# A change to a kernel

A Trainium2 kernel in raw Bass. Each change is traced through the code before it is run; then its result is given, and at the end why.

## The inputs

From the reference program:

~~~python
D_MODEL = 2048
BATCH = 1
SEQ = 512
DEPTH = 1
CHUNK = 64
Q_BLOCK = 128
D_MIX = D_MODEL
FOX_WIDTH = D_MIX // 2
GLA_WIDTH = D_MIX - FOX_WIDTH
FOX_HEAD_DIM = 128
FOX_HEADS = FOX_WIDTH // FOX_HEAD_DIM
GLA_HEADS = 4
GLA_DV = GLA_WIDTH // GLA_HEADS
GLA_DK = GLA_DV // 2
GLA_KEY_WIDTH = GLA_HEADS * GLA_DK
GLA_GATE_RANK = 16
GLA_GATE_TEMP = 16.0
D_FF = 4 * D_MODEL
N_MOD = 6
EPS = 1e-6
IN_SIZES = (FOX_WIDTH, FOX_WIDTH, FOX_WIDTH, FOX_HEADS,
            GLA_KEY_WIDTH, GLA_KEY_WIDTH, GLA_WIDTH, GLA_GATE_RANK, GLA_WIDTH)
IN_OFFSETS = tuple(int(o) for o in np.cumsum(IN_SIZES)[:-1])
D_IN_PROJ = int(sum(IN_SIZES))
kernel_name = "hymba_fox_gla_sandwich_adaln_block"
_drawn_inputs = setup_inputs
def setup_inputs(seed: int = 0) -> dict:
    key = jax.random.key(seed)
    ks = jax.random.split(key, 20)
    nrm = lambda k, shape, s: jax.random.normal(k, shape, jnp.float32) * s
    gain = lambda k, shape: 1.0 + nrm(k, shape, 0.02)
    L = DEPTH
    return {
        "x": nrm(ks[0], (BATCH, SEQ, D_MODEL), 1.0),
        "c": nrm(ks[1], (BATCH, D_MODEL), 1.0),
        "w_ada": nrm(ks[2], (L, D_MODEL, N_MOD * D_MODEL), 0.5 * D_MODEL ** -0.5),
        "b_ada": nrm(ks[3], (L, N_MOD * D_MODEL), 0.02),
        "g_pre_mix": gain(ks[4], (L, D_MODEL)),
        "g_post_mix": gain(ks[5], (L, D_MODEL)),
        "w_in": nrm(ks[6], (L, D_MODEL, D_IN_PROJ), D_MODEL ** -0.5),
        "b_fgate": 2.0 + nrm(ks[7], (L, FOX_HEADS), 0.1),
        "w_gla_a2": nrm(ks[8], (L, GLA_GATE_RANK, GLA_KEY_WIDTH), GLA_GATE_RANK ** -0.5),
        "b_gla_a2": nrm(ks[9], (L, GLA_KEY_WIDTH), 0.02),
        "g_fox_out": gain(ks[10], (L, FOX_HEADS, FOX_HEAD_DIM)),
        "g_gla_out": gain(ks[11], (L, GLA_HEADS, GLA_DV)),
        "w_out": nrm(ks[12], (L, D_MIX, D_MODEL), D_MIX ** -0.5),
        "g_pre_mlp": gain(ks[13], (L, D_MODEL)),
        "g_post_mlp": gain(ks[14], (L, D_MODEL)),
        "w_mlp_in": nrm(ks[15], (L, D_MODEL, D_FF), D_MODEL ** -0.5),
        "w_mlp_out": nrm(ks[16], (L, D_FF, D_MODEL), D_FF ** -0.5),
    }
def setup_inputs(seed=0):
    import zlib
    import numpy as np
    out = dict(_drawn_inputs(seed))
    spreads = {}
    factors = {'g_pre_mix': 6.624,
     'g_post_mix': 21.421,
     'b_fgate': 6.149,
     'b_gla_a2': 8.0,
     'g_fox_out': 200.0,
     'g_gla_out': 70.855,
     'g_pre_mlp': 84.828,
     'g_post_mlp': 106.097}
    for name, (base, spread) in spreads.items():
        noise = np.random.default_rng([zlib.crc32(name.encode()), seed]).standard_normal(out[name].shape)
        drawn = base * np.exp(spread * noise) if base else spread * noise
        out[name] = __import__('jax').numpy.asarray(drawn.astype(out[name].dtype))
    for name, factor in factors.items():
        out[name] = (out[name] * factor).astype(out[name].dtype)
    return out
~~~

## The kernel

This version passes the check below. Parts that the changes do not touch are left out, as marked.

~~~python
from contextlib import ExitStack
import numpy as np
import concourse.bass as bass
from concourse import mybir
F32 = mybir.dt.float32
F32R = mybir.dt.float32r
ALU = mybir.AluOpType
ACT = mybir.ActivationFunctionType
AX_X = mybir.AxisListType.X
P = 128
KIB = 1024
def build_block(nc, x, c, w_ada, b_ada, g_pre_mix, g_post_mix, w_in, b_fgate, w_gla_a2, b_gla_a2,
                g_fox_out, g_gla_out, w_out, g_pre_mlp, g_post_mlp, w_mlp_in, w_mlp_out, out):
    _, SEQ, D = x.shape
    KT = D // P
    TB = SEQ // P
    FOX_HEADS, FOX_DIM = g_fox_out.shape[1:]
    GLA_HEADS, GLA_DV = g_gla_out.shape[1:]
    RANK, GLA_KEYS = w_gla_a2.shape[1:]
    GLA_DK = GLA_KEYS // GLA_HEADS
# ... lines 21 to 23 left out
    CHUNK = 64
# ... lines 25 to 38 left out
    QA, QB, KA, KB, VA, VB = range(6)
# ... lines 40 to 43 left out
    CG = D // 512
    FBLK = 512
    FBS = D_FF // FBLK
# ... lines 47 to 72 left out
    with ExitStack() as ctx:
        base = 16512
        R_A = base
# ... lines 76 to 80 left out
        R_GG = R_AD + 16 * KIB
# ... lines 82 to 97 left out
        y_t1 = at("y_t1", [P, 2, 4, 512], R_A + 16 * KIB)
        y_t2 = at("y_t2", [P, 2, 4, 512], R_A + 32 * KIB)
# ... lines 100 to 158 left out
        gg = at("gg", [P, D], R_GG)
# ... lines 160 to 170 left out
        ident = small("ident", [P, P])
# ... lines 172 to 182 left out
        GATE_ROWS = (0, 32, 64)
# ... lines 184 to 189 left out
        neg_half = small("neg_half", [P, 16])
        ss = small("ss", [P, 16])
        ms = small("ms", [P, 16])
        rstd = small("rstd", [P, 16])
# ... lines 194 to 204 left out
        x1_dram = nc.dram_tensor("x1_scratch", (SEQ, D), F32, kind="Internal").ap()
        x1_t = x1_dram.rearrange("(t p) d -> p t d", p=P)
        hid_dram = nc.dram_tensor("hid_scratch", (FBS - 2, P, 14, 2 * HALF), F32, kind="Internal").ap()
        def sem(name):
            return ctx.enter_context(nc.semaphore(name))
# ... lines 210 to 307 left out
        xn2_dve = sem("xn2_dve")
# ... lines 309 to 319 left out
        t_pool = sem("t_pool")
        t_seam = sem("t_seam")
        v_hi = sem("v_hi")
        v_lo = sem("v_lo")
        v_used = sem("v_used")
        y_init = sem("y_init")
        ev_x = sem("ev_x")
        ev_w = sem("ev_w")
# ... lines 328 to 336 stand in the diff
        o_row = sem("o_row")
        def arrived_group(r, mm):
            return 16 * GROUP_DMAS * (r * (MM_G // 2) + mm // 2 + 1)
        def arrived_out(cg, mm):
            return RAW_OUT + 16 * (cg * (MM_O // 2) + mm // 2 + 1)
# ... lines 342 to 347 left out
        UNITS = FBS
        unit_at = [(q, dc, q) for q in range(UNITS // 2 - 2) for dc in range(2)]
        unit_at += [(6, 0, 6), (7, 0, 7), (7, 1, 7), (6, 1, 8)]
        PAIR_OF = [0, 1, 2, 3, 4, 5, 6, 7, 6]
        SETS = len(PAIR_OF)
# ... lines 353 to 358 stand in the diff
            order = [(7 * u + i, h) for i in range(7) for h in range(2)]
            if u == 0:
                order[0:6] = [(i, h) for h in range(2) for i in range(3)]
            halves += order
        half_at = {nh: i for i, nh in enumerate(halves)}
        def product_end(n):
            return half_at[n, 1] + 1
# ... lines 366 to 368 left out
        for u in range(UNITS):
            q = raw_at[u]
            raw_at.append((q[NEXT], q[B22], q[B11], q[B12], q[B21]))
        def raw_of(u, p):
            if p == P6:
                return v_sum
            return v_raw[raw_at[u][{P1: B11, P3: B22, P2: B21, P7: B12, P5: B11, P4: B21}[p]]]
        raw_uses = [[(u, role) for u in range(UNITS + 1) for role in range(4) if raw_at[u][role] == s]
# ... lines 377 to 393 left out
        def psum_of(u, p):
            if p == P2 and u == 0:
                return Q
            return {P1: X, P2: X, P3: W, P6: Y, P5: Y, P7: Q, P4: Q}[p]
        diag = v_sum[:, 0, 0:P]
        def out_psum(cg):
            return pair[(X, W)[cg // 2]][:, cg % 2, :]
        def quarters(dc):
            return y_t1[:, :, dc, :], y_t1[:, :, 2 + dc, :], y_t2[:, :, dc, :], y_t2[:, :, 2 + dc, :]
        PIECES = [(slice(h * HALF, (h + 1) * HALF), k) for h in range(2) for k in range(KT // 2)]
        PIECES += [(slice(0, SEQ), k) for k in range(KT // 2, KT)]
# ... lines 405 to 419 left out
        def halves_of(i, part):
            return 3 * i + part + 1
# ... lines 422 to 435 left out
        def _(sp):
# ... lines 437 to 439 left out
            def load_fox(r, mm, wait=True):
# ... lines 441 to 443 left out
                for k in range(2):
                    src = w_in_t[:, 2 * mm + k, 0:3 * FOX_WIDTH].rearrange("p (s n) -> p s n", s=3)
                    to = dst[:, k, :].rearrange("p (s n) -> p s n", s=3)
                    for part in (slice(0, 2), slice(2, 3)):
                        sp.dma_start(to[:, part, :], src[:, part, bass.ds(r * 2 * P, 2 * P)])\
                            .then_inc(w_in_s[mm % 2], 16)
            def load_gla(h, mm):
                slot_free((FOX_GROUPS + h) * MM_G + mm)
                dst = group_view(w_raw[mm % 2])
                k = slice(2 * mm, 2 * mm + 2)
# ... lines 454 to 481 left out
            def load_m2(u, role):
                dst = v_raw[raw_at[u][role]]
                f_half, d_half = ((0, 0), (1, 0), (1, 1), (0, 1))[role]
                col = d_half * (D // 2) + unit_at[u][1] * 512
# ... lines 486 to 494 left out
            def load_x1(role):
                t = ROLE_OF_T.index(role)
                s = raw_at[UNITS][role]
# ... lines 498 to 502 left out
            def load_f(f, i):
                sp.wait_ge(am_used, f * F_ITEMS + (F_USED + i - 1))
                for part, col in enumerate((SCALE_F, SHIFT_F)):
                    sp.dma_start(af_item[i % 2][:, :, part, :],
                                 w_ada_t[:, 2 * i:2 * i + 2, bass.ds(f * 512 + col, 512)]).then_inc(am_in[i % 2], 16)
            def load_g(h, i):
                sp.wait_ge(am_used, h * G_ITEMS + (G_USED + i - 1))
                for part in range(2):
                    k = 4 * i + 2 * part
# ... lines 512 to 641 left out
            for u in range(UNITS):
# ... lines 643 to 646 left out
                def next_operand(i):
                    sp.wait_ge(v_used, product_end(n + i))
                    load_hidden(7 * group + 8 + i)
                if u:
                    sp.wait_ge(v_lo, product_end(n - 7 + P4))
                load_next(u + 1, B11)
                if first and group < SETS - 1:
                    if u:
                        sp.wait_ge(v_used, product_end(n - 7 + P4))
# ... lines 656 to 658 left out
                sp.wait_ge(v_lo, product_end(n + P3))
                sp.wait_ge(t_dve, 2 * u + 2)
                sp.wait_ge(t_pool, 2 * u + 1)
# ... lines 662 to 665 left out
                sp.wait_ge(v_lo, product_end(n + P7))
# ... lines 667 to 669 left out
                sp.wait_ge(v_lo, product_end(n + P5))
# ... lines 671 to 674 left out
            def store_half(t, half, done, count):
                sp.wait_ge(done, count)
                row = v_raw[raw_at[UNITS][ROLE_OF_T[t]]]
                sp.dma_start(out_t[:, t, half * D // 2:(half + 1) * D // 2], row[:, half, :]).then_inc(out_done, 16)
# ... lines 679 to 694 left out
        def _(pe):
# ... lines 696 to 791 left out
            def fox_out_transpose(f, j):
                pe.wait_ge(fox_norm, 8 * f + j + 1)
                return pe.transpose(BB[:, P:2 * P], f_o[:, :], ident[:, :])
            def gla_slot(s, h, last_head=False):
# ... lines 796 to 803 left out
                if s in (1, 3):
                    if s == 3:
                        pe.wait_ge(gla_v_tok, 2 * h + 1)
                    for t in range(TB):
                        last = pe.transpose(BB[:, t * P:t * P + P], grp[:, GV0 + s // 2, t * P:t * P + P], ident[:, :])
                    last.then_inc(gla_v_tr, 1)
                if s == 8:
                    pe.wait_ge(gla_kd, h + 1)
                    for t in range(TB):
                        last = pe.transpose(BA[:, t * P:t * P + P], g_e[:, t * P:t * P + P], ident[:, :])
                    last.then_inc(gla_k_tr, 1)
                if s in (10, 13):
# ... lines 816 to 819 left out
                    for n in range(4):
                        t, rows = (n + 4 * (s == 13)) // 2, slice(CHUNK * (n % 2), CHUNK * (n % 2) + CHUNK)
                        last = pe.matmul((BA, BB)[n % 2][:, (n // 2) * GLA_DV:(n // 2 + 1) * GLA_DV],
                                         kd_tok[rows, t, :], gv_tok[rows, t, :], start=True, stop=True)
                    last.then_inc(gla_u, 1)
                if s in (16, 17):
                    if s == 16:
                        pe.wait_ge(gla_state, 2 * h + 2)
                    for n in range(4):
                        ch = n + 4 * (s == 17)
                        rows = slice(CHUNK * (n % 2), CHUNK * (n % 2) + CHUNK)
                        last = pe.matmul((BA, BB)[s - 16][rows, (n // 2) * GLA_DV:(n // 2 + 1) * GLA_DV],
# ... lines 832 to 834 left out
                if s in (23, 24):
# ... lines 836 to 838 left out
                    for t in range(TB):
                        last = pe.transpose((BA, BB)[half][:, t * P:t * P + P],
                                            g_o[:, t, half * P:half * P + P], ident[:, :])
# ... lines 842 to 847 left out
            pe.transpose(BB[:, 0:KT], rows_c[:, :], ident[0:KT, 0:KT]).then_inc(c_steps, 1)
            pe.wait_ge(rows_in, 16 * 9)
            pe.transpose(bank[5][:, 0:6 * KT], rows_a[:, :], ident[0:6 * KT, 0:6 * KT])
            pe.transpose(bank[5][:, 128:148], rows_b[:, :], ident[0:20, 0:20]).then_inc(rows_steps, 1)
            for k in range(KT):
# ... lines 853 to 857 left out
                for t in range(TB):
                    last = pe.transpose(bank[k % TILES][:, t * P:t * P + P], x_raw[:, t, k * P:k * P + P], ident[:, :])
# ... lines 860 to 870 left out
            for _ in range(WARM_FILL):
                pe.transpose(BB[:, 0:P], ident[:, :], ident[:, :])
# ... lines 873 to 923 left out
            def first_fox_slot(s):
                if s == 0:
                    pe.wait_ge(fz_steps, CUM_READY)
                    for t in range(TB):
                        last = pe.transpose(BA[:, t * FOX_HEADS:(t + 1) * FOX_HEADS],
                                            f_z[32:40, t * P:t * P + P], ident[32:40, 32:40])
# ... lines 930 to 940 left out
            def x1_transpose(n):
                cols, k = PIECES[n]
                if n < 4:
                    pe.wait_ge(y_mul, (CG - 1) * TB + n + 1)
                else:
                    pe.wait_ge(mod_tmp, KT + n - 3)
# ... lines 947 to 957 stand in the diff
            TRANSPOSES_AT = {0: (2, 3), 1: (4, 5), 2: (6,), 3: (7,), 6: (8,), 7: (9, 10)}
            TRANSPOSES_AT.update({n - 3: (n,) for n in range(11, N_PIECES)})
            def out_steps(cg):
                steps = [(k, t) for k in range(KT) for t in range(TB)]
                if cg == CG - 1:
# ... lines 963 to 965 left out
                for k, t in steps:
# ... lines 967 to 987 left out
                    cols = slice(t * P, t * P + P)
# ... lines 989 to 1050 left out
            for i, (n, h) in enumerate(halves):
# ... lines 1052 to 1057 left out
                pe.wait_ge(v_lo, i + 1)
# ... lines 1059 to 1063 left out
                if h == 0:
# ... lines 1065 to 1072 left out
                    if (u and p == P2) or p == P6:
# ... lines 1074 to 1076 left out
                    if p == P5:
# ... lines 1078 to 1084 left out
                for m, tt in steps:
                    cols = slice(m * HALF + tt * P, m * HALF + tt * P + P)
                    w = slice(m * 512, m * 512 + 512)
# ... lines 1088 to 1091 left out
            x1_row = v_raw[raw_at[UNITS][ROLE_OF_T[3]]]
            pe.wait_ge(x1_in[3], 16)
            pe.wait_ge(ev_x, UNITS + 1)
            pe.wait_ge(ev_w, UNITS)
            for cg in range(CG):
                pe.matmul(out_psum(cg), ident[:, :], x1_row[:, cg // 2, cg % 2 * 512:cg % 2 * 512 + 512],
# ... lines 1098 to 1103 stand in the diff
            def split_hi(m, arrived, n, view=whole_view):
                act.wait_ge(w_in_s[n], arrived)
                act.wait_ge(w_used, m - 1)
                act.activation(view(w_hi[n]), view(w_raw[n]), ACT.Copy).then_inc(hi_done, 1)
            def split_hi_mlp(j):
# ... lines 1109 to 1113 left out
                act.activation(m1_hi[m1_slot(j)][:, :], w_raw[j % 2][:, :], ACT.Copy).then_inc(hi_done, 1)
# ... lines 1115 to 1117 left out
            def evict_fox(r):
                for b in range(0, TILES, 2):
                    act.wait_ge(tile_sum, tile_count(r, b))
                    act.activation(grp[:, b, :], bank[b][:, :], ACT.Copy,
                                   scale=FOX_DIM ** -0.5 if b == QA else 1.0).then_inc(ev_act, 1)
            def evict_gla(r):
                for b in range(0, GLA_TILES, 2):
# ... lines 1125 to 1128 left out
                    act.activation(grp[:, b, :], bank[b][:, :], ACT.Copy).then_inc(ev_act, 1)
            def ada_times_c(q, half):
                if half == 0:
                    act.wait_ge(ada_in[0], 16 * (q - Q_GF + 1))
                for k in range(half * KT // 2, (half + 1) * KT // 2):
                    last = act.activation(ada0[0][:, k, :], ada0[0][:, k, :], ACT.Copy,
                                          scale=c_act[:, k:k + 1])
# ... lines 1136 to 1145 left out
            def fox_slot(s, f):
                if s == 1:
                    act.wait_ge(fox_v_tr, 2 * f + 1)
                    act.activation(fv_tok[:, 0, :, :], BB[:, :].rearrange("p (t d) -> p t d", t=TB), ACT.Copy)\
                        .then_inc(fox_v_tok, 1)
                    act.wait_ge(fox_v_tr, 2 * f + 2)
                    act.activation(fv_tok[:, 1, :, :], BA[:, :].rearrange("p (t d) -> p t d", t=TB), ACT.Copy)\
# ... lines 1153 to 1166 left out
                if s % 3 == 0 and 6 <= s <= 27:
# ... lines 1168 to 1172 left out
                    act.activation(prob_t[:, 0:n], BB[:, 0:n], ACT.Copy).then_inc(fox_p_tok, 1)
            def fox_bias(f, j):
# ... lines 1175 to 1177 left out
                act.activation(bias[:, 0:(i + 1) * P], cumb[j // TB][:, 0:(i + 1) * P], ACT.Identity,
                               scale=-1.0, bias=cumq[:, i, bass.ds(head, 1)]).then_inc(fox_bias_ready, 1)
            def gla_slot(s, h):
# ... lines 1181 to 1183 left out
                if s in (2, 4):
                    half = s // 2 - 1
                    act.wait_ge(gla_v_tr, 2 * h + s // 2)
                    act.activation(gv_tok[:, :, half * P:half * P + P],
                                   BB[:, :].rearrange("p (t d) -> p t d", t=TB), ACT.Copy).then_inc(gla_v_tok, 1)
# ... lines 1189 to 1191 left out
                if s == 5:
                    act.wait_ge(gla_cum, h + 1)
                    act.activation(g_dif[:, :, :], g_dif[:, :, :], ACT.Exp, scale=1.0 / GATE_TEMP)
                    act.activation(decay[:, :], g_cum[:, :, CHUNK - 1], ACT.Exp, scale=1.0 / GATE_TEMP)\
                        .then_inc(gla_decay, 1)
                    act.activation(sig, grp[:, GR0:GR1 + 1, :], ACT.Exp, scale=-1.0).then_inc(gla_sig_e, 1)
                if s == 9:
                    act.wait_ge(gla_k_tr, h + 1)
                    act.activation(kd_tok[:, :, :], BA[:, :].rearrange("p (t d) -> p t d", t=TB), ACT.Copy)\
                        .then_inc(gla_k_tok, 1)
                if s in (17, 18):
                    n = s - 17
                    act.wait_ge(gla_o, 2 * h + n + 1)
                    act.activation(g_o[:, 2 * n:2 * n + 2, :],
                                   (BA, BB)[n][:, :].rearrange("p (t d) -> p t d", t=2), ACT.Copy,
                                   scale=GLA_DK ** -0.5).then_inc(gla_o_tok, 1)
            def gate_hi(h):
                act.wait_ge(am_used, h * G_ITEMS + (G_USED + G_ITEMS))
                act.wait_ge(am_sum, h + G_COL)
                act.activation(gg_hi[:, :], gg[:, bass.ds(h * 512, 512)], ACT.Copy).then_inc(gg_hi_done, 1)
            def as_rows(dst, src):
                act.dma_start(dst, src.rearrange("o (k p) -> (o k) p", p=P)).then_inc(rows_in, 16)
            for n, src in enumerate((g_pre_mix[0:1, :], b_ada[0:1, SHIFT_M:SHIFT_M + D],
                                     b_ada[0:1, SCALE_M:SCALE_M + D], b_ada[0:1, SHIFT_F:SHIFT_F + D],
                                     b_ada[0:1, SCALE_F:SCALE_F + D], g_pre_mlp[0:1, :])):
# ... lines 1217 to 1221 left out
            act.activation(c_act[:, :], BB[:, 0:KT], ACT.Exp, scale=-1.0).then_inc(c_steps, 1)
            act.wait_ge(c_steps, C_ACT)
            def scale_x(t):
                act.wait_ge(x_rstd, t + 1)
                act.activation(x_raw[:, t, :], x_raw[:, t, :], ACT.Copy, scale=rstd[:, t:t + 1]).then_inc(xn_ready, 1)
# ... lines 1227 to 1233 left out
            for k in range(KT):
                act.wait_ge(x_tr, k + 1)
                act.activation(xn_t[:, k, :], bank[k % TILES][:, :], ACT.Copy).then_inc(xt_act, 1)
            def fill_operand(k):
                act.wait_ge(am_col, k // 4 + 1)
                act.activation(in_tmp[:, k, :], xn_t[:, k, :], ACT.Copy, scale=mod_a[:, k:k + 1]).then_inc(fill_tmp, 1)
            def first_hi(m):
                act.wait_ge(w_in_s[m], arrived_group(0, m))
                act.wait_ge(fill_used, fill_read(4 * m + 1))
                act.activation(group_view(w_hi[m]), group_view(w_raw[m]), ACT.Copy).then_inc(hi_done, 1)
            def modulate(k):
                act.wait_ge(am_col, S_BLOCKS + k // 4 + 1)
                act.wait_ge(fill_used, fill_read(k // 2))
                act.activation(in_tmp[:, k, :], xn_t[:, k, :], ACT.Identity, scale=mod_a[:, k:k + 1],
                               bias=mod_b[:, k:k + 1]).then_inc(mod_tmp, 1)
                act.wait_ge(mod_tmp, k + 1)
                act.activation(in_hi[:, k, :], in_tmp[:, k, :], ACT.Copy).then_inc(mod_hi, 1)
            def park(h):
                act.wait_ge(fill_used, FILL_TILE + h)
                act.activation(gg[:, h * 512:h * 512 + 512], bank[h][:, :], ACT.Copy).then_inc(fill_park, 1)
            def fill_w_hi(u):
# ... lines 1255 to 1259 left out
                act.activation(fill_hi[i % 2][:, :, :, :], fill_w[u][:, :, :, :], ACT.Copy).then_inc(fill_halves, 1)
            def fill_x_hi(k):
                act.wait_ge(fill_tmp, k + 1)
                act.activation(in_hi[:, k, :], in_tmp[:, k, :], ACT.Copy).then_inc(fill_halves, 1)
# ... lines 1264 to 1296 left out
            def cat_half(k):
# ... lines 1298 to 1303 left out
                act.activation(in_hi[:, k, :], cat[:, k, :], ACT.Copy).then_inc(cat_hi, 1)
# ... lines 1305 to 1369 left out
            def modulate_first(n):
                cols, k = PIECES[n]
                act.wait_ge(x_tr, KT + n + 1)
                act.activation(in_tmp[:, k, cols], bank[4 + n % 4][:, cols], ACT.Identity, scale=mod_a[:, k:k + 1],
                               bias=mod_b[:, k:k + 1]).then_inc(mod_tmp, 1)
            def modulated_hi(n):
                cols, k = PIECES[n]
                act.wait_ge(mod_tmp, KT + n + 1)
                act.activation(in_hi[:, k, cols], in_tmp[:, k, cols], ACT.Copy).then_inc(mod_hi, 1)
# ... lines 1379 to 1408 left out
            def hidden(b):
# ... lines 1410 to 1427 left out
                act.activation(hr[:, 0:3, :], hf[:, 7:10, :], ACT.Copy).then_inc(h_hi, 1)
# ... lines 1429 to 1432 left out
                act.activation(hr[:, 3:7, :], hf[:, 10:14, :], ACT.Copy).then_inc(h_hi, 1)
# ... lines 1434 to 1448 left out
            def raw_ready(u, p, h):
# ... lines 1450 to 1452 left out
                elif p == P5:
# ... lines 1454 to 1458 left out
                elif p == P6 and u == 0:
                    act.wait_ge(t_seam, h + 1)
                elif p == P6:
                    act.wait_ge(t_pool, 2 * u + 1)
                else:
                    act.wait_ge(t_pool, 2 * u + 2)
            def start_y(u):
                act.wait_ge(v_used, product_end(7 * u + P1))
                if u:
                    act.wait_ge(ev_y, 2 * u)
                for tt in range(2):
                    last = act.activation(pair[Y][:, tt, :], pair[X][:, tt, :], ACT.Copy)
                last.then_inc(y_init, 1)
            def first_copy(p, quarter, done):
                act.wait_ge(v_used, product_end(p))
                act.activation(quarters(0)[quarter], pair[psum_of(0, p)][:, :, :], ACT.Copy).then_inc(done, 1)
            FIRST_COPY = {6: (P1, 0, ev_x), 7: (P3, 1, ev_w), 11: (P6, 2, ev_y), 13: (P7, 3, ev_q)}
            def square_out(k):
                t, cg, done, count = SQUARES[k]
                act.wait_ge(done, count)
                if k >= 4:
                    act.wait_ge(o_sq, k - 3)
                part = (y_t2, y_t1)[t // 2][:, t % 2, cg, :]
                act.activation(o_junk[:, k % 4, :], part, ACT.Square, accum_out=ss[:, t * CG + cg:t * CG + cg + 1])\
                    .then_inc(o_sq, 1)
            def finished(u):
                c12 = (ev_w, UNITS + 1) if u == UNITS - 1 else (ev_y, 2 * u + 2)
                return (ev_x, u + 2), c12, (ev_y, 2 * u + 2), (ev_q, 2 * u + 3)
            SQUARES = []
            for dc, u in ((0, U_DC0), (1, UNITS - 1)):
# ... lines 1489 to 1494 left out
            def split_operand(i):
# ... lines 1496 to 1504 left out
                act.activation(v_op[i % 4][:, 0, :], raw_of(u, p)[:, h, :], ACT.Copy).then_inc(v_hi, 1)
# ... lines 1506 to 1508 left out
            for i in range(5, len(halves)):
                split_operand(i)
                if i in FIRST_COPY:
                    first_copy(*FIRST_COPY[i])
                if i % 14 == 5:
# ... lines 1514 to 1520 stand in the diff
                act.activation(v_raw[raw_at[UNITS][ROLE_OF_T[3]]][:, cg // 2, cg % 2 * 512:cg % 2 * 512 + 512],
                               out_psum(cg), ACT.Copy).then_inc(o_row, 1)
        @block.vector
        def _(dve):
            def split_lo(m, n, view=whole_view):
# ... lines 1526 to 1546 left out
            def evict_gla(r, h, tiles):
                for b in tiles:
                    if b == GQ:
                        dve.wait_ge(fill_park, GLA_HEADS)
                        dve.tensor_scalar(grp[:, b, :], gg[:, bass.ds(h * 512, 512)], v_col[:, bass.ds(h, 1)], None,
# ... lines 1552 to 1555 left out
            def split_a2(h):
# ... lines 1557 to 1559 left out
                rows = slice(GATE_ROWS[2], GATE_ROWS[2] + RANK)
                dve.tensor_tensor(a2_r[rows, :], a2h[rows, :], a2_r[rows, :].bitcast(F32), ALU.subtract)\
# ... lines 1562 to 1576 left out
            def f_columns(f, gates):
# ... lines 1578 to 1580 left out
                scale, shift = mod_a[:, bass.ds(f * 4, 4)], mod_b[:, bass.ds(f * 4, 4)]
                dve.tensor_tensor(shift, BA[:, 4:8], cols_a[:, bass.ds(f * 4 + C_SHF, 4)], ALU.add)
                dve.tensor_tensor(scale, BA[:, 0:4], cols_a[:, bass.ds(f * 4 + C_SCF, 4)], ALU.add)
                dve.drain()
                dve.tensor_tensor(scale, scale, cols_a[:, bass.ds(f * 4 + C_GPRE2, 4)], ALU.mult).then_inc(am_col, 1)
# ... lines 1586 to 1603 left out
            def g_item(h, i, half):
# ... lines 1605 to 1607 left out
                total = gg[:, bass.ds(h * 512, 512)]
# ... lines 1609 to 1619 left out
            def gate_lo(h, hi):
                part = bass.ds(h * 512, 512)
                dve.tensor_tensor(gg_lo[:, part], gg[:, part], hi[:, :].bitcast(F32), ALU.subtract).then_inc(gg_lo_done, 1)
            def g_rows(h, src, rows):
                dve.wait_ge(am_sum, h + (G_COL + 1))
                dve.wait_ge(bg_in, 32 * (h + 1))
                part = gg[:, bass.ds(h * 512, 512)]
                dve.tensor_tensor(part, src[:, :], rows[:, 0, :], ALU.add)
                dve.drain()
                dve.tensor_tensor(part, part, rows[:, 1, :], ALU.mult).then_inc(am_col, 1)
            def gate_row(q, k, src):
                dve.wait_ge(bg_in, 32 * (GLA_HEADS + k + 1))
                dve.wait_ge(ada_sum, q + 1)
                part = gg[:, bass.ds(k * 2 * P, 2 * P)]
                dve.tensor_tensor(part, src[:, 0:2 * P], bg_bc[:, 0, :], ALU.add)
                dve.drain()
                dve.tensor_tensor(part, part, bg_bc[:, 1, :], ALU.mult).then_inc(ada_col, 1)
# ... lines 1637 to 1639 left out
            def fox_slot(s, f, gates=False):
                if s % 3 == 0 and 3 <= s <= 24:
                    j = s // 3 - 1
                    n = (j % TB + 1) * P
                    diag = slice(n - P, n)
# ... lines 1645 to 1648 left out
                    dve.tensor_tensor(bias[:, diag], bias[:, diag], causal[:, :], ALU.min)
# ... lines 1650 to 1767 left out
            def add_am(n):
# ... lines 1769 to 1773 left out
                for j in range(4):
                    part = (total, am_odd)[j % 2][:, :]
# ... lines 1776 to 1778 left out
                    if i or j > 1:
                        dve.scalar_tensor_tensor(part, item, c_k, part, ALU.mult, ALU.add).then_inc(am_used, 1)
                    else:
                        dve.tensor_scalar(part, item, c_k, None, ALU.mult).then_inc(am_used, 1)
# ... lines 1783 to 1785 left out
            def scale_x(t):
                dve.wait_ge(x_rstd, t + 1)
                dve.tensor_scalar(x_raw[:, t, :], x_raw[:, t, :], rstd[:, t:t + 1], None, ALU.mult).then_inc(xn_ready, 1)
# ... lines 1789 to 1887 left out
            dve.tensor_tensor(g_prod[:, :, :], wm_raw[:, :, :],
                              mod_b[:, :].rearrange("p (k o) -> p k o", o=1).to_broadcast([P, KT, 40]), ALU.mult)
# ... lines 1890 to 1914 left out
            dve.tensor_tensor_scan(f_z[32:40, :], ones[32:40, 0:1].to_broadcast([8, SEQ]), f_a[32:40, :], 0.0,
# ... lines 1916 to 1957 left out
            def gain_y(cg, t):
                dve.wait_ge(y_sq, cg * TB + t + 1)
                cols = slice(cg * 512, cg * 512 + 512)
                dve.tensor_tensor(y[:, t, cols], bank[4 * (cg % 2) + t][:, :], gg[:, cols], ALU.mult).then_inc(y_mul, 1)
            def scale_x1(t, cols=slice(0, D)):
                dve.wait_ge(x1_rstd, t + 1)
                dve.tensor_scalar(y[:, t, cols], x_res[:, t, cols], rstd[:, 4 + t:5 + t], None, ALU.mult)\
                    .then_inc(xn2_dve, 1)
            for cg in range(CG):
# ... lines 1967 to 1973 left out
                if cg == 1:
                    last = slice((GLA_HEADS - 1) * 512, GLA_HEADS * 512)
                    dve.drain()
                    dve.tensor_copy(gg_hi_last[:, :], gg[:, last])
# ... lines 1978 to 1993 left out
            def add_y(t, cols):
                dve.wait_ge(xres_in[t], 16)
                dve.wait_ge(y_rstd, t + 1)
                dve.scalar_tensor_tensor(x_res[:, t, cols], y[:, t, cols], rstd[:, t:t + 1], x_res[:, t, cols],
# ... lines 1998 to 2003 left out
            ALL, LEFT, RIGHT = slice(0, D), slice(0, D // 2), slice(D // 2, D)
# ... lines 2005 to 2009 left out
            def second_unit(part):
                dve.wait_ge(hi_done, M_MLP + 2)
                dve.wait_ge(w_used, M_MLP - 1)
                half = slice(1024 * part, 1024 * part + 1024)
                dve.tensor_tensor(m1_lo[m1_slot(1)][:, half], w_raw[1][:, half], m1_hi[m1_slot(1)][:, half].bitcast(F32),
                                  ALU.subtract).then_inc((m1_part, lo_done)[part], 1)
            scale_x1(0)
            scale_x1(1)
# ... lines 2018 to 2024 left out
            add_y(2, LEFT)
# ... lines 2026 to 2028 left out
            add_y(TB - 1, LEFT)
            piece_lo(4)
            add_y(TB - 1, RIGHT)
            dve.wait_ge(x1_ss, 3)
            dve.tensor_scalar(ms[:, 6:7], ss_x[:, 2:3], 1.0 / D, EPS, ALU.mult, ALU.add).then_inc(x1_sq, 1)
            piece_lo(5)
            second_unit(1)
            dve.wait_ge(x1_ss, TB)
# ... lines 2037 to 2046 stand in the diff
                cols, k = PIECES[n]
                dve.wait_ge(x_tr, KT + n + 1)
                dve.tensor_scalar(in_tmp[:, k, cols], bank[4 + n % 4][:, cols], mod_a[:, k:k + 1], mod_b[:, k:k + 1],
                                  ALU.mult, ALU.add).then_inc(mod_tmp, 1)
            modulate_piece(SECOND)
            scale_x1(TB - 1, slice(D // 4, D // 2))
            piece_lo(SECOND)
            modulate_piece(SECOND + 1)
            for n in range(SECOND + 2, N_SECOND):
                modulate_piece(n)
                piece_lo(n - 1)
                if n in (SECOND + 3, SECOND + 4):
                    scale_x1(n - SECOND - 1, RIGHT)
# ... lines 2060 to 2069 left out
            def hidden(b):
                hf, hr = hid_f[b % 2], hid_r[b % 2]
                halves_of_k = (slice(0, HALF), slice(HALF, 2 * HALF)) if b == LAST else (slice(0, 2 * HALF),)
# ... lines 2073 to 2086 left out
                for part, (a, z) in enumerate(((0, 3), (3, 7))):
                    dve.wait_ge(h_hi, 2 * b + part + 1)
                    dve.tensor_tensor(hr[:, 7 + a:7 + z, :], hf[:, 7 + a:7 + z, :], hr[:, a:z, :].bitcast(F32),
                                      ALU.subtract).then_inc(h_lo, 1)
                    if b == LAST and part == 0:
# ... lines 2092 to 2112 left out
            def split_operand(i):
# ... lines 2114 to 2116 left out
                dve.tensor_tensor(v_op[i % 4][:, 1, :], raw_of(u, p)[:, h, :],
                                  v_op[i % 4][:, 0, :].bitcast(F32), ALU.subtract).then_inc(v_lo, 1)
            def b12_sums(u, third):
# ... lines 2120 to 2126 left out
                else:
                    done, count = raw_arrived(u, B12)
                    dve.wait_ge(done, count)
                    dve.wait_ge(v_lo, product_end(7 * u + P1))
                    dve.tensor_tensor(v_raw[q[B11]][:, :, :], v_raw[q[B11]][:, :, :], v_raw[q[B12]][:, :, :],
                                      ALU.subtract).then_inc(t_dve, 1)
            def seam_b12(h, third=False):
# ... lines 2134 to 2137 left out
                if h == 0:
                    done, count = raw_arrived(0, B12)
                    dve.wait_ge(done, count)
                    dve.wait_ge(v_lo, product_end(P1))
                return dve.tensor_tensor(b11, b11, b12, ALU.subtract)
            def seam_b21(h):
                b21 = v_raw[raw_at[0][B21]][:, h, :]
                if h == 0:
                    dve.wait_ge(v_lo, product_end(P2))
# ... lines 2147 to 2154 left out
            def add_product(n):
# ... lines 2156 to 2158 left out
                if p == P1 or u == 0 and p in (P3, P6, P7):
# ... lines 2160 to 2162 left out
                dve.wait_ge(v_used, product_end(n))
# ... lines 2164 to 2176 left out
                elif p == P6:
# ... lines 2178 to 2180 left out
                elif p == P5:
                    dve.wait_ge(ev_w, u + 1)
                    dve.wait_ge(ev_q, 2 * u + 2)
                    if u == UNITS - 1:
                        add(c12, False).then_inc(ev_w, 1)
                    else:
                        add(c12, False)
                    add(c22, False).then_inc(ev_y, 1)
                elif u < UNITS - 1:
                    add(c21, False).then_inc(ev_q, 1)
# ... lines 2191 to 2196 stand in the diff
                    gate_row(Q_GF + FBS // 2 - 1, FBS // 2 - 1, bank[3])
                    hidden(LAST)
                elif i not in (4, 5):
                    if i == 6:
                        seam_b12(1).then_inc(t_dve, 1)
# ... lines 2202 to 2207 left out
                if i == 7:
                    dve.wait_ge(t_seam, 2)
                    dve.sem_inc(t_pool, 1)
                if i == 8:
                    seam_b12(1, True).then_inc(t_dve, 1)
                    seam_b21(0)
                if i == 10:
                    seam_b21(1).then_inc(t_pool, 1)
# ... lines 2216 to 2230 stand in the diff
                add_product(evicted)
                evicted += 1
            def mean_square(t):
                rows = ss[:, t * CG:(t + 2) * CG].rearrange("p (t c) -> p t c", t=2)
                dve.tensor_reduce(ss4[:, t:t + 2], rows, AX_X, ALU.add)
                dve.drain()
                dve.tensor_scalar(ms[:, t:t + 2], ss4[:, t:t + 2], 1.0 / D, EPS, ALU.mult, ALU.add).then_inc(o_ss, 1)
            def out_half(t, half):
                x1 = v_raw[raw_at[UNITS][ROLE_OF_T[t]]][:, half, :]
                part = (y_t2, y_t1)[t // 2][:, t % 2, 2 * half:2 * half + 2, :].rearrange("p c n -> p (c n)")
                dve.wait_ge(x1_in[t], 16)
# ... lines 2242 to 2253 stand in the diff
            dve.wait_ge(o_sq, 14)
            gain(y_t2[:, :, 3, :], 3)
# ... lines 2256 to 2265 stand in the diff
        def _(pool):
            def inverse_root(dst, mean, total, n):
                pool.tensor_scalar(mean, total, 1.0 / n, EPS, ALU.mult, ALU.add)
                pool.drain()
                return pool.tensor_tensor(dst, mean, neg_half[:, 0:mean.shape[1]], ALU.pow)
            def ada_second(q):
                pool.wait_ge(ada_in[1], 16 * (q - Q_GF + 1))
                unit = ada0[1]
                pool.tensor_tensor(unit[:, :, :], unit[:, :, :],
                                   c_act[:, :].rearrange("p (k o) -> p k o", o=1).to_broadcast([P, KT, P]), ALU.mult)\
                    .then_inc(ada_mul[1], 1)
            pool.memset(ident[:, :], 0.0)
            pool.memset(ones[:, :], 1.0)
            pool.drain()
            pool.affine_select(out=ident[:, :], in_=ident[:, :], compare_op=ALU.not_equal, fill=1.0,
# ... lines 2281 to 2285 left out
            pool.memset(neg_half[:, :], -0.5)
# ... lines 2287 to 2292 left out
            for t in range(TB):
                pool.wait_ge(x_ss, t + 1)
                inverse_root(rstd[:, t:t + 1], ms[:, t:t + 1], ss[:, t:t + 1], D).then_inc(x_rstd, 1)
            def x1_root(t):
                if t < 2:
                    pool.wait_ge(x1_ss, t + 1)
                    last = inverse_root(rstd[:, 4 + t:5 + t], ms[:, 4 + t:5 + t], ss_x[:, t:t + 1], D)
                else:
                    pool.wait_ge(x1_sq, t - 1)
                    last = pool.tensor_tensor(rstd[:, 4 + t:5 + t], ms[:, 4 + t:5 + t], neg_half[:, 0:1], ALU.pow)
                last.then_inc(x1_rstd, 1)
            def fox(f):
                for s in range(32):
                    if s % 3 == 1 and 4 <= s <= 25:
                        j = (s - 4) // 3
                        pool.wait_ge(fox_ss, 8 * f + j + 1)
                        pool.tensor_tensor(f_r[:, j:j + 1], f_ms[:, j:j + 1], neg_half[:, 0:1], ALU.pow)\
                            .then_inc(fox_rstd, 1)
            def gla(h):
                pool.wait_ge(gla_ss, h + 1)
                pool.tensor_tensor(rstd[:, 0:TB], ms[:, 0:TB], neg_half[:, 0:TB], ALU.pow).then_inc(gla_rstd, 1)
# ... lines 2314 to 2319 left out
            def y_root(t):
                pool.wait_ge(y_gate, t + 1)
                inverse_root(rstd[:, t:t + 1], ms[:, t:t + 1], ss4[:, t:t + 1], D).then_inc(y_rstd, 1)
# ... lines 2323 to 2334 left out
            def b22_sums(u):
                q = raw_at[u]
                pool.wait_ge(t_pool, 2 * u)
# ... lines 2338 to 2340 left out
                pool.wait_ge(v_lo, product_end(7 * (u - 1) + P6))
                for h in range(2):
                    for m in range(2):
                        cols = slice(m * 512, m * 512 + 512)
                        last = pool.tensor_tensor(v_sum[:, h, cols], v_raw[q[B22]][:, h, cols],
                                                  v_raw[q[B11]][:, h, cols], ALU.add)
                last.then_inc(t_pool, 1)
                pool.wait_ge(t_pool, 2 * u + 1)
                pool.wait_ge(v_lo, product_end(7 * u + P2))
                for h in range(2):
                    for m in range(2):
                        cols = slice(m * 512, m * 512 + 512)
# ... lines 2353 to 2374 stand in the diff
    import concourse.bacc as bacc
    from concourse.bass_utils import run_bass_kernel_spmd
    nc = bacc.Bacc("TRN2", target_bir_lowering=False, num_devices=1)
    arrays, args = {}, []
    for name in _INS:
        a = np.ascontiguousarray(inputs[name])
# ... lines 2381 to 2387 left out
~~~

## The check

Each version is built for the chip and then run in the instruction-level simulator with its race detector on. The run must end, and the outputs must be finite and agree with the reference within bounds. A version can fail by a data race, a semaphore race, a deadlock, NaN or inf, wrong values, a read of memory that it has not written, or a refusal by the build. The simulator fills memory that was never written with NaN and refuses most reads of bytes that still belong to an earlier tile.

## Change 1, to the kernel above

~~~diff
--- before.py
+++ after.py
@@ -328,9 +328,9 @@
         ev_y = sem("ev_y")
         ev_q = sem("ev_q")
         o_sq = sem("o_sq")
-        o_mul = sem("o_mul")
         o_ss = sem("o_ss")
         o_rstd = sem("o_rstd")
+        o_mul = sem("o_mul")
         o_ready = sem("o_ready")
         o_diag = sem("o_diag")
         o_pe = sem("o_pe")
@@ -353,6 +353,7 @@
         U_DC0 = UNITS - 3
         P1, P3, P2, P6, P7, P5, P4 = range(7)
         HID_SLOT = (0, 6, 2, 4, 5, 3, 1)
+        GAINS_AFTER = (7 * (U_DC0 + 1) + P6, 7 * (UNITS - 1) + P6)
         EARLY_ADDS = (7 * (U_DC0 + 1) + P6, 7 * (UNITS - 1) + P6)
         halves = []
         for u in range(UNITS):
@@ -947,11 +948,11 @@
                 if n == 0:
                     pe.wait_ge(xn2_dve, 2)
                 if n == SECOND:
-                    pe.wait_ge(xn2_dve, TB)
+                    pe.wait_ge(xn2_dve, TB + 1)
                 if n == SECOND + 4:
-                    pe.wait_ge(xn2_dve, TB + 1)
+                    pe.wait_ge(xn2_dve, TB + 2)
                 if n == N_SECOND:
-                    pe.wait_ge(xn2_dve, TB + 3)
+                    pe.wait_ge(xn2_dve, TB + 4)
                 for t in range(cols.start // P, cols.stop // P):
                     last = pe.transpose(bank[4 + n % 4][:, t * P:t * P + P], y[:, t, k * P:k * P + P], ident[:, :])
                 last.then_inc(x_tr, 1)
@@ -1098,6 +1099,7 @@
                           start=True, stop=False)
                 if cg == 0:
                     pe.wait_ge(o_diag, 1)
+                    pe.wait_ge(o_mul, 1)
                 pe.matmul(out_psum(cg), diag, y_t1[:, 1, cg, :], start=False, stop=True).then_inc(o_pe, 1)
         @block.scalar
         def _(act):
@@ -1514,7 +1516,13 @@
                     start_y(i // 14)
                 if 14 * (U_DC0 + 1) + 6 <= i < 14 * (U_DC0 + 1) + 14:
                     square_out(i - 14 * (U_DC0 + 1) - 6)
-            for k in range(8, 16):
+            for k in range(8, 12):
+                square_out(k)
+            act.wait_ge(t_pool, 2 * UNITS)
+            act.wait_ge(v_lo, product_end(7 * (UNITS - 1) + P6))
+            act.wait_ge(o_rstd, 2)
+            act.activation(diag, ident[:, :], ACT.Copy, scale=rstd[:, 3:4]).then_inc(o_diag, 1)
+            for k in range(12, 16):
                 square_out(k)
             for cg in range(CG):
                 act.wait_ge(o_pe, cg + 1)
@@ -2037,10 +2045,11 @@
             dve.tensor_scalar(ss_x[:, TB + 1:TB + 2], ss_x[:, TB - 1:TB], D * EPS, None, ALU.add)
             piece_lo(6)
             dve.drain()
-            scale_x1(2, LEFT)
+            scale_x1(2, slice(0, D // 4))
             dve.wait_ge(x1_ss, TB + 1)
             dve.tensor_scalar(ms[:, 7:8], ss_x[:, TB:TB + 1], ss_x[:, TB + 1:TB + 2], 1.0 / D, ALU.add, ALU.mult)\
                 .then_inc(x1_sq, 1)
+            scale_x1(2, slice(D // 4, D // 2))
             scale_x1(TB - 1, slice(0, D // 4))
             piece_lo(7)
             def modulate_piece(n):
@@ -2191,6 +2200,9 @@
                 else:
                     for tt in range(2):
                         dve.tensor_tensor(c21[:, tt, :], src[:, tt, :], c21[:, tt, :], ALU.add).then_inc(ev_q, 1)
+            def gain(part, cg):
+                columns = gg[:, cg * 512:cg * 512 + 512].rearrange("p (o n) -> p o n", o=1).to_broadcast([P, 2, 512])
+                return dve.tensor_tensor(part, part, columns, ALU.mult)
             evicted = 0
             for i in range(len(halves)):
                 if i == 3:
@@ -2216,15 +2228,17 @@
                 while i - (3 if evicted in EARLY_ADDS else 4) >= product_end(evicted) - 1:
                     if evicted != P2:
                         add_product(evicted)
+                    if evicted in GAINS_AFTER:
+                        rows, squares = (y_t1, 4) if evicted // 7 == U_DC0 + 1 else (y_t2, 8)
+                        dve.wait_ge(o_sq, squares)
+                        gain(rows[:, :, 0, :], 0)
+                        gain(rows[:, :, 2, :], 2)
                     evicted += 1
                 u = i // 14
                 if u and i % 14 == 1:
                     b12_sums(u, False)
                 if u and i % 14 == 3:
                     b12_sums(u, True)
-            def gain(part, cg):
-                columns = gg[:, cg * 512:cg * 512 + 512].rearrange("p (o n) -> p o n", o=1).to_broadcast([P, 2, 512])
-                dve.tensor_tensor(part, part, columns, ALU.mult)
             dve.wait_ge(o_sq, 10)
             gain(y_t1[:, :, 1, :], 1)
             while evicted < 7 * UNITS - 1:
@@ -2242,12 +2256,9 @@
                 dve.scalar_tensor_tensor(x1, part, rstd[:, t:t + 1], x1, ALU.mult, ALU.add).then_inc(o_ready, 1)
             dve.wait_ge(o_sq, 12)
             mean_square(2)
-            gain(y_t1[:, :, 3, :], 3)
-            dve.wait_ge(o_mul, 2)
-            dve.wait_ge(t_pool, 2 * UNITS)
+            gain(y_t1[:, :, 3, :], 3).then_inc(o_mul, 1)
             dve.drain()
             dve.wait_ge(o_rstd, 1)
-            dve.tensor_scalar(diag, ident[:, :], rstd[:, 3:4], None, ALU.mult).then_inc(o_diag, 1)
             out_half(2, 0)
             add_product(7 * UNITS - 1)
             out_half(2, 1)
@@ -2256,10 +2267,9 @@
             dve.wait_ge(o_sq, 16)
             mean_square(0)
             gain(y_t2[:, :, 1, :], 1)
-            dve.wait_ge(o_mul, 4)
             dve.drain()
-            dve.wait_ge(o_rstd, 2)
             for t in range(2):
+                dve.wait_ge(o_rstd, 3 + t)
                 for half in range(2):
                     out_half(t, half)
         @block.gpsimd
@@ -2353,22 +2363,14 @@
                         b21 = v_raw[q[B21]][:, h, cols]
                         last = pool.tensor_tensor(b21, b21, v_sum[:, h, cols], ALU.subtract)
                 last.then_inc(t_pool, 1)
-            def times_gain(y_rows, cg, squares):
-                pool.wait_ge(o_sq, squares)
-                gain = gg[:, cg * 512:cg * 512 + 512].rearrange("p (o n) -> p o n", o=1).to_broadcast([P, 2, 512])
-                pool.tensor_tensor(y_rows[:, :, cg, :], y_rows[:, :, cg, :], gain, ALU.mult).then_inc(o_mul, 1)
             for u in range(1, UNITS):
                 b22_sums(u)
-                if u == U_DC0 + 1:
-                    times_gain(y_t1, 0, 4)
-                    pool.wait_ge(v_lo, product_end(7 * u + P5))
-                    times_gain(y_t1, 2, 4)
-            times_gain(y_t2, 2, 8)
-            times_gain(y_t2, 0, 8)
             pool.wait_ge(o_ss, 1)
-            pool.tensor_tensor(rstd[:, 2:4], ms[:, 2:4], neg_half[:, 2:4], ALU.pow).then_inc(o_rstd, 1)
+            for t in (2, 3):
+                pool.tensor_tensor(rstd[:, t:t + 1], ms[:, t:t + 1], neg_half[:, t:t + 1], ALU.pow).then_inc(o_rstd, 1)
             pool.wait_ge(o_ss, 2)
-            pool.tensor_tensor(rstd[:, 0:2], ms[:, 0:2], neg_half[:, 0:2], ALU.pow).then_inc(o_rstd, 1)
+            for t in (0, 1):
+                pool.tensor_tensor(rstd[:, t:t + 1], ms[:, t:t + 1], neg_half[:, t:t + 1], ALU.pow).then_inc(o_rstd, 1)
 _INS = ["x", "c", "w_ada", "b_ada", "g_pre_mix", "g_post_mix", "w_in", "b_fgate", "w_gla_a2", "b_gla_a2",
         "g_fox_out", "g_gla_out", "w_out", "g_pre_mlp", "g_post_mlp", "w_mlp_in", "w_mlp_out"]
 def kernel(**inputs):
~~~

### Trace

1. Diff in order.
 - Semaphore `o_mul` is declared later.
 - `GAINS_AFTER` is added, equal to `EARLY_ADDS`.
 - `x1_transpose` waits on `xn2_dve` for one more in three places.
 - PE gains `wait_ge(o_mul, 1)` before the first `diag` matmul.
 - ACT splits its last squares 8..15 into 8..11 and 12..15, and between them writes `diag` (in `v_sum`) from `ident` and `rstd[:, 3:4]`.
 - DVE splits `scale_x1(2, LEFT)` in two around the `ms[:, 7:8]` instruction.
 - `gain` moves up and returns its instruction. Two pairs of gains on `y_t1`/`y_t2` columns 0 and 2 move from Pool to DVE.
 - DVE's tail loses its waits on `o_mul` and `t_pool`, and its `diag` write. `o_rstd` now counts to 4.
 - Pool loses `times_gain` and raises `rstd` one column at a time.

2. `xn2_dve` counts, with TB = 512/128 = 4. The order of `scale_x1` calls is now: row 0 (1), row 1 (2), row 2 first quarter (3), row 2 second quarter (4), row 3 first quarter (5), row 3 second quarter (6), then two RIGHT calls (7, 8). PE waits 5 = TB+1 at SECOND, 6 = TB+2 at SECOND+4 and 8 = TB+4 at N_SECOND. Each value includes the same bytes of `y` as before. The wait for 2 at n == 0 is unaffected. Any other wait on this semaphore would be in lines left out.

3. Does the earlier `ms[:, 7:8]` instruction read settled data? `ss_x[:, TB+1]` is written before `dve.drain()`, and the read follows it. `x1_ss` at TB+1 is still waited for. `x1_root(3)` waits `x1_sq` 2, which this instruction supplies, and `scale_x1(TB - 1, ...)` follows it on DVE, so the order still feeds itself. The provider of the fifth `x1_ss` is left out; PE cannot have been waiting for row 2's second quarter alone, because that had no separate count.

4. First pair of gains. UNITS is 8192/512 = 16, U_DC0 = 13, so `GAINS_AFTER` = (7·14+3, 7·15+3) = (101, 108). For n = 101, `product_end` is 14·14+8 = 204, and the early offset gives i − 3 ≥ 203, so i = 206 = 14·14+10. There DVE waits `o_sq` 4. ACT calls `square_out(3)` at i = 14·14+9 = 205, after splitting operand 205.

5. Can that wait form a cycle? The squares of unit 13 need at most `ev_x` 15, `ev_y` 28 and `ev_q` 29. DVE's latest of these is product 97 (P4 of unit 13): `product_end` 196, so i = 199. It is done before 206. ACT's splits up to 205 need PE to have used older operands; DVE's `v_lo` for those came earlier in its loop. P6 operands need `t_pool` 2·14+1, given by `b22_sums(14)`, which waits only for earlier `v_lo` and loads. No link leads back to DVE's step 206.

6. Bytes in the first pair. `quarters(dc)` puts dc = 0 in columns 0 and 2, and units 14 and 15 both have dc = 1, so the later `add_product` calls touch columns 1 and 3. Squares 0..3 read rows 2 and 3 at those two columns if they are ordered as the old `times_gain(y_t1, 0, 4)` demanded; the list's fill lines are left out, but the count 4 is unaltered. ACT is strict FIFO, so `o_sq` 4 means those reads are over. DVE's own older writes were seen by ACT through `ev_*` before the squares, so the in-place read is also ordered behind them.

7. Second pair. n = 108 has `product_end` 218, so i = 220, within the 224 halves. `o_sq` 8 comes from ACT at i = 14·14+13 = 209. The tuple picks `(y_t2, 8)` because 108 // 7 = 15 ≠ 14. Product 109 then goes at i = 223, and the later while takes 110. `evicted` ends at 111 as the final `add_product(7 * UNITS - 1)` expects.

8. Operands: `gain` on DVE has two SBUF inputs, all 128 partitions from 0, with a broadcast middle dim; the same form already ran for columns 1 and 3. `gg` is written by DVE's `gate_row`, whose last call is in the loop's first trips, many products and waits before i = 206.

9. PE's matmuls read `y_t1[:, 1, cg, :]`, all four columns. Column 0, 2 and 1 gains precede the `dve.drain()` inside `mean_square(2)`; the column 3 gain follows and carries `o_mul` 1. PE waits for that before its first `diag` matmul and stays in order after. The other factor is guarded by `o_diag`.

10. `diag` occupies `v_sum[:, 0, 0:P]`. Its last users: Pool writes and reads it in `b22_sums(15)`; DVE and ACT split it for P6 of unit 15. Pool's last increment is `t_pool` 2 + 2·15 = 32 = 2·UNITS, waited for. DVE's read ends with `v_lo` 218, waited for, and DVE's split reads ACT's half first, so ACT's own read is past too. Should the removed DVE order have hidden something? DVE wrote `diag` after its own splits; the new `v_lo` wait replaces precisely that order.

11. `o_rstd`. Pool raises 1 for column 2, 2 for column 3, 3 for column 0, 4 for column 1. DVE's `out_half(2, ...)` reads column 2 after 1; ACT reads column 3 after 2; DVE reads columns 0 and 1 after 3 and 4. All increments are Pool's, in its order. `ms[:, 2:4]` is covered by `o_ss` 1, and `ms[:, 0:2]` by `o_ss` 2. A one-column `pow` on Pool and an ACT Copy with `scale=rstd[...]` both have earlier counterparts (`x1_root`, `scale_x`).

12. Tail cycle? ACT does squares 8..11, then waits `o_rstd` 2. That needs `o_ss` 1, for which DVE needs `o_sq` 10, product 110 and `o_sq` 12. Squares 8..11 are the `y_t1` ones; c12's `ev_w` UNITS+1 is raised by product 110, after `o_sq` 10, as before. Pool reaches the `o_ss` wait after unit 15's sums, which need none of squares 8..15. Then ACT writes `diag` and goes to 12..15; DVE's wait for `o_sq` 14 comes after all it must supply. PE's matmuls hold no resource either needs.

13. Removed waits. DVE's `o_mul` 2 and 4 covered Pool's gains, now DVE's, and drains stand before `out_half` in both places. DVE's `t_pool` wait served `diag`; the `x1` rows that `out_half` writes arrive by DMA, with `x1_in[t]` waited for. Pool's `v_lo` wait for P5 sat only in unit 14, between two gains; `b22_sums` for the other units runs without it and has its own waits for `t_pool` and `v_lo`.

14. Forecast: the riskiest new access is ACT's write of `diag` over `v_sum`, closed by `act.wait_ge(t_pool, 2 * UNITS)` with the `v_lo` wait after it. Counts, ranges and order all close; what is left is unseen waits on `xn2_dve` and the square order. The version should pass.

Verdict before the run: it passes the check (chance of passing: 89 in 100).

### Result

The version passed the check. It also gave the right result on a Trainium2 chip.

## Why change 1 passed

A near version failed with a data race:

~~~text
RaceCondition: Single-core race (core 0)
READ(y_t1_63) without proper synchronization with prior op WRITE(y_t1_63) which is DVE instruction #1612, but this READ is only synchronized with DVE instructions through #1611.
Prior Instruction I-17598 : DVE TensorTensor out=[dt.float32@y_t1_63_set+1536:[[4096, 128], [2048, 2], [1, 512]]] in=[dt.float32@y_t1_63_set+1536:[[4096, 128], [2048, 2], [1, 512]], dt.float32@gg_160_set+1536:[[2048, 128], [0, 2], [1, 512]]] op=AluOpType.mult 
[cut]
~~~

From that version to this one:

~~~diff
--- before.py
+++ after.py
@@ -331,4 +331,5 @@
         o_ss = sem("o_ss")
         o_rstd = sem("o_rstd")
+        o_mul = sem("o_mul")
         o_ready = sem("o_ready")
         o_diag = sem("o_diag")
@@ -1099,4 +1100,5 @@
                 if cg == 0:
                     pe.wait_ge(o_diag, 1)
+                    pe.wait_ge(o_mul, 1)
                 pe.matmul(out_psum(cg), diag, y_t1[:, 1, cg, :], start=False, stop=True).then_inc(o_pe, 1)
         @block.scalar
@@ -2201,5 +2203,5 @@
             def gain(part, cg):
                 columns = gg[:, cg * 512:cg * 512 + 512].rearrange("p (o n) -> p o n", o=1).to_broadcast([P, 2, 512])
-                dve.tensor_tensor(part, part, columns, ALU.mult)
+                return dve.tensor_tensor(part, part, columns, ALU.mult)
             evicted = 0
             for i in range(len(halves)):
@@ -2255,5 +2257,5 @@
             dve.wait_ge(o_sq, 12)
             mean_square(2)
-            gain(y_t1[:, :, 3, :], 3)
+            gain(y_t1[:, :, 3, :], 3).then_inc(o_mul, 1)
             dve.drain()
             dve.wait_ge(o_rstd, 1)
~~~

The change moves the write of `diag` from DVE to ACT. Before, PE's wait on `o_diag` came from a DVE instruction issued after all the gains on `y_t1`, and DVE's own `dve.drain()` stood between the last gain and that write, so `o_diag` also covered the column 3 gain. ACT's `o_diag` rests on `o_rstd` 2, hence on `o_ss` 1, raised in `mean_square(2)`, which stands before `gain(y_t1[:, :, 3, :], 3)`. It therefore says nothing about that gain.

The line that keeps PE right is `pe.wait_ge(o_mul, 1)`, fed by `gain(y_t1[:, :, 3, :], 3).then_inc(o_mul, 1)`. The earlier gains lie before the drain in `mean_square(2)`.

The near version lacks exactly this pair. Its message names the write: a DVE multiply on `y_t1` at element offset 1536 = 3·512 with `gg` at 1536, the column 3 gain. The reader had synchronized with DVE only through the instruction before it. The message as cut does not name the reader, but the only wait that the repair adds is PE's, and PE reads that column in its last `diag` matmul, `y_t1[:, 1, 3, :]`.

The rule comes from the message and the Bass rule that cross-engine dependencies need a wait; the Trainium skill's overview likewise says engines run in parallel and synchronize only through semaphores.

The trace in hindsight. The forecast was right. Step 9 decided it: column 3's gain follows `mean_square(2)` and "carries `o_mul` 1", for which PE waits. The near version's race shows that this wait is needed.

Step 10 asks whether the removed DVE order hid something and answers only for `v_sum`; the order that `o_diag` lost towards the column 3 gain is met in step 9. Step 14 calls ACT's write of `diag` the riskiest access; the near version broke at PE's read of `y_t1` instead.

Step 5 says too much in one place: `b22_sums(14)` does not wait "only for earlier `v_lo` and loads", since the printed code also waits on `t_pool`, and lines 2338 to 2340 are left out. Those `t_pool` counts come from Pool's own earlier sums and, the first two, from DVE at i = 7 and i = 10, so these waits do not lead back to DVE's step 206. Steps 2, 3 and 6 rest partly on left-out lines (other `xn2_dve` waits, the provider of the fifth `x1_ss`, the fill of `SQUARES`); the pass settles these for the simulator's schedule, and the chip gave the right result.

To carry over. When a write that raises a semaphore moves to another engine, list every earlier instruction of the old engine that the semaphore also covered for its waiter, and check that a wait of the waiter still covers each one.
